# A change to a kernel

A Trainium2 kernel in raw Bass. Each change is traced through the code before it is run; then its result is given, and at the end why.

## The inputs

From the reference program:

~~~python
D_MODEL = 1024
BATCH = 1
SEQ = 512
DEPTH = 1
MEM_LEN = 256
HEAD_DIM = 64
EPS = 1e-6
A_HEADS = 6
A_PATTERNS = ((128, 1), (512, 4), (2048, 16))
N_BUCKETS = 32
REL_MAX_DIST = 2048
B_HEADS = 4
B_KEY_DIM = 64
B_VAL_DIM = 96
B_CHUNK = 64
C_HEADS = 4
N_EXPERTS = 64
TOP_K = 8
N_GROUPS = 8
TOPK_GROUPS = 4
EXPERT_HIDDEN = 256
SHARED_HIDDEN = 256
ROUTED_SCALE = 2.5
MOE_BLOCK = 128
A_WIDTH = A_HEADS * HEAD_DIM
B_QK_WIDTH = B_HEADS * B_KEY_DIM
B_WIDTH = B_HEADS * B_VAL_DIM
C_WIDTH = C_HEADS * HEAD_DIM
N_BRANCHES = 3
IN_SPLITS = (A_WIDTH, A_WIDTH, A_WIDTH, B_QK_WIDTH, B_QK_WIDTH, B_WIDTH, B_WIDTH, C_WIDTH, N_BRANCHES * D_MODEL)
IN_WIDTH = sum(IN_SPLITS)
kernel_name = 'hybrid_dilated_hgrn2_memxattn_moe_block'
_drawn_inputs = setup_inputs
def setup_inputs(seed: int = 0) -> dict:
    key = jax.random.key(seed)
    ks = jax.random.split(key, 24)
    f32 = jnp.float32
    def nrm(k, shape, scale):
        return jax.random.normal(k, shape, f32) * scale
    def gain(k, shape):
        return 1.0 + 0.02 * jax.random.normal(k, shape, f32)
    L = DEPTH
    return {
        'x': nrm(ks[0], (BATCH, SEQ, D_MODEL), 1.0),
        'mem': nrm(ks[1], (BATCH, MEM_LEN, D_MODEL), 1.0),
        'attn_norm_g': gain(ks[2], (L, D_MODEL)),
        'w_in': nrm(ks[3], (L, D_MODEL, IN_WIDTH), D_MODEL ** -0.5),
        'q_norm_a': gain(ks[4], (L, HEAD_DIM)),
        'k_norm_a': gain(ks[5], (L, HEAD_DIM)),
        'rel_bias': nrm(ks[6], (N_BUCKETS, A_HEADS), 0.1),
        'lb_logits': nrm(ks[7], (DEPTH + 1, B_QK_WIDTH), 0.5),
        'out_norm_b': gain(ks[8], (L, B_WIDTH)),
        'mem_norm_g': gain(ks[9], (L, D_MODEL)),
        'w_mem_kv': nrm(ks[10], (L, D_MODEL, 2 * C_WIDTH), D_MODEL ** -0.5),
        'q_norm_c': gain(ks[11], (L, HEAD_DIM)),
        'k_norm_c': gain(ks[12], (L, HEAD_DIM)),
        'w_branch_a': nrm(ks[13], (L, A_WIDTH, D_MODEL), A_WIDTH ** -0.5),
        'w_branch_b': nrm(ks[14], (L, B_WIDTH, D_MODEL), B_WIDTH ** -0.5),
        'w_branch_c': nrm(ks[15], (L, C_WIDTH, D_MODEL), C_WIDTH ** -0.5),
        'w_out': nrm(ks[16], (L, D_MODEL, D_MODEL), D_MODEL ** -0.5),
        'ffn_norm_g': gain(ks[17], (L, D_MODEL)),
        'w_router': nrm(ks[18], (L, D_MODEL, N_EXPERTS), D_MODEL ** -0.5),
        'router_bias': nrm(ks[19], (L, N_EXPERTS), 0.01),
        'w_exp_up': nrm(ks[20], (L, N_EXPERTS, D_MODEL, 2 * EXPERT_HIDDEN), D_MODEL ** -0.5),
        'w_exp_down': nrm(ks[21], (L, N_EXPERTS, EXPERT_HIDDEN, D_MODEL), EXPERT_HIDDEN ** -0.5),
        'w_shared_up': nrm(ks[22], (L, D_MODEL, 2 * SHARED_HIDDEN), D_MODEL ** -0.5),
        'w_shared_down': nrm(ks[23], (L, SHARED_HIDDEN, D_MODEL), SHARED_HIDDEN ** -0.5),
    }
def setup_inputs(seed=0):
    import zlib
    import numpy as np
    out = dict(_drawn_inputs(seed))
    spreads = {}
    factors = {'q_norm_a': 3.409, 'mem_norm_g': 2.954, 'q_norm_c': 3.559}
    for name, (base, spread) in spreads.items():
        noise = np.random.default_rng([zlib.crc32(name.encode()), seed]).standard_normal(out[name].shape)
        drawn = base * np.exp(spread * noise) if base else spread * noise
        out[name] = __import__('jax').numpy.asarray(drawn.astype(out[name].dtype))
    for name, factor in factors.items():
        out[name] = (out[name] * factor).astype(out[name].dtype)
    return out
~~~

## The kernel

This version passes the check below. Parts that the changes do not touch are left out, as marked.

~~~python
from contextlib import ExitStack
import numpy as np
import concourse.bass as bass
from concourse import mybir
F32 = mybir.dt.float32
F32R = mybir.dt.float32r
I32 = mybir.dt.int32
U32 = mybir.dt.uint32
ALU = mybir.AluOpType
ACT = mybir.ActivationFunctionType
AX = mybir.AxisListType
P = 128
D, T, M = 1024, 512, 256
KD, NT, NM = D // P, T // P, M // P
HD = 64
AW, BK, BV, CW = 6 * HD, 4 * HD, 4 * 96, 4 * HD
VD = 96
EPS = 1e-6
LEVELS = 7
E, FH = 64, 256
# ... lines 21 to 23 left out
SPAN = T + P
QA, KA, VA, QB, IB, OG, QC, GATES = 0, 384, 768, 1152, 1664, 2048, 2432, 2688
A_PAIRS, C_PAIRS = 3, 2
# ... lines 27 to 38 stand in the diff
    level = np.where(c >= r, np.bitwise_xor(r, c), 1000)
    square = np.stack([r == c, r + c == P - 1, np.broadcast_to(c, (P, P)), r < c, np.ones((P, P)), level], 1)
    d = T - 1 - np.arange(SPAN)
    times = ((d >= 0) & (d <= 128)).astype(int) + ((d >= 0) & (d % 4 == 0)) + ((d >= 0) & (d % 16 == 0))
    far = 16 + (np.log(np.maximum(d, 1).astype(np.float32) / np.float32(16)) / np.float32(np.log(128.0))
                * np.float32(16)).astype(np.int32)
# ... lines 45 to 52 stand in the diff
    }
def ahead(n, last):
    return min(max(BLOCKS * (TURN - n) - LEAD, 0), BLOCKS) if last else BLOCKS
def view(a, *shape):
    names = "abcd"[:len(shape)]
    return a if len(shape) == 1 else a.rearrange(
        f"p ({' '.join(names)}) -> p {' '.join(names)}", **dict(zip(names[1:], shape[1:])))
def bcast(a, *shape):
    return a.broadcast_to(list(shape))
def build(nc, io, out, const, u_dram, table_dram, debug=None):
    ctx = ExitStack()
    with ctx:
        def sem(name):
# ... lines 66 to 70 left out
        def at(offset, *shape):
            return view(arena[:, offset:offset + int(np.prod(shape))], *shape)
        def take(*shape):
            offset = top[0]
            top[0] += int(np.prod(shape))
            assert top[0] <= words, top[0]
# ... lines 77 to 82 stand in the diff
        x_at = take(NT, D)
        x_tok = at(x_at, NT, D)
        hT_at = take(KD, T)
        bias_at = take(6, T)
        bias = at(bias_at, 6, T)
        ring_at = take(3, KD, T)
        gates_at = take(3 * KD, T)
# ... lines 90 to 94 left out
        ib_at, og_at = take(NT, BV), take(NT, BV)
        ib, og = at(ib_at, NT, BV), at(og_at, NT, BV)
        qc = at(take(NT, CW), NT, CW)
        staging_at = take(2, NT, P)
# ... lines 99 to 101 left out
        logits_at = take(2, T)
# ... lines 103 to 127 left out
        ro = [at(ib_at + n * 256, NT, E) for n in range(16)]
        (score, choice, masked, masked2, picked, weight, place) = ro[0:7]
        router_bias = at(ib_at + 11 * 256, E)
        rs = at(ib_at + 11 * 256 + E, 1024)
        def rounded(name, offset, *shape):
            n = int(np.prod(shape))
            tensor = nc.alloc_sbuf_tensor_at(name, [P, n], F32R, offset=arena_base + 4 * offset)
            return view(tensor[:, 0:n], *shape)
# ... lines 136 to 145 left out
        s_down_w = at(logits_at, 2, D)
        front_raw = [arena[:, ring_at + 2048 * n:ring_at + 2048 * (n + 1)] for n in range(2)]
# ... lines 148 to 168 stand in the diff
        eps = small[:, 298:299]
        ps = [ctx.enter_context(nc.psum_tensor(f"bank{n}", [P, 512], F32)) for n in range(8)]
        c_in = [sem(f"const_in{n}") for n in range(12)]
        x_in = [sem(f"x_in{t}") for t in range(NT)]
        mem_in = sem("mem_in")
        front_in = [sem(f"front_in{s}") for s in range(2)]
        front_high, front_low, front_used = map(sem, ("front_high", "front_low", "front_used"))
        f_done, f_high, f_low, gains_done, gains_out = map(sem, ("f_done", "f_high", "f_low", "gains_done", "gains_out"))
# ... lines 177 to 179 left out
        v_step = sem("v_step")
# ... lines 181 to 188 left out
        qk_done, max_ready, exp_done, pT_done, pT_out, pv_done, y_done = map(
            sem, ("qk_done", "max_ready", "exp_done", "pT_done", "pT_out", "pv_done", "y_done"))
        gate_done, gate_tanh, gate_out = map(sem, ("gate_done", "gate_tanh", "gate_out"))
        x_again, s_down_in = sem("x_again"), sem("s_down_in")
        yT_done, yT_high, yT_low, mix_done, mix_taken, mixed, mixT_high, mixT_low = map(
            sem, ("yT_done", "yT_high", "yT_low", "mix_done", "mix_taken", "mixed", "mixT_high", "mixT_low"))
        x1_done, x1_ready, x1_squared, x1_rooted, u_ready = map(sem, ("x1_done", "x1_ready", "x1_squared", "x1_rooted", "u_ready"))
        u_stored, uT_done, uT_high, uT_low, router_high, router_low = map(
            sem, ("u_stored", "uT_done", "uT_high", "uT_low", "router_high", "router_low"))
        r_done, r_tanh, r_turned, picked_ready, place_done, routed = map(sem, ("r_done", "r_tanh", "r_turned", "picked_ready", "place_done", "routed"))
        s_up, s_tanhed, s_hidden, s_hidT_done, s_hidT_out, s_down, out_ready, out_stored = map(
# ... lines 200 to 211 stand in the diff
        def block_shape(w):
            if w < G0:
# ... lines 214 to 228 left out
        for kind, k in plan:
            if kind == "group":
                units += [(groups[k][0], t) for t in range(tiles_of.get(groups[k][0], NT))]
            elif kind not in ("level", "increments"):
                units.append((kind, k))
        number = {u: n for n, u in enumerate(units)}
# ... lines 235 to 240 stand in the diff
            if w < G0:
                return (unit_done, group_done(w // 2)) if w % 2 else (front_used, w // 2 + 1)
# ... lines 243 to 249 left out
        def _(sp):
            for t in range(NT):
                sp.dma_start(x_tok[:, t, :], io["x"][0, t * P:(t + 1) * P, :]).then_inc(x_in[t], 16)
            for name, r0 in (("attn_norm_g", 0), ("mem_norm_g", 8), ("lb_logits", 20)):
                src = io[name].rearrange("a (k p) -> (a k) p", p=P)
# ... lines 255 to 286 left out
            for h in range(6):
                src = bass.AP(table_dram.tensor, h * SPAN, [[1, P], [1, T]])
# ... lines 289 to 292 left out
            with sp.Fori(0, (B0 - G0) // 2 - 1) as i:
                for q in range(2):
                    sp.wait_ge(front_low, i * 2 + (G0 + q + 1))
                    src = w_in[:, :, bass.ds(i * 512 + (GATES + 256 * (q + 2)), 256)]
                    sp.dma_start(raw_block(G0 + q), src).then_inc(front_in[q], 16)
# ... lines 298 to 300 left out
            sp.wait_ge(max_ready, A_PAIRS * UNITS)
            sp.dma_start(ffn_gain, bcast(io["ffn_norm_g"], P, D)).then_inc(c_in[11], 16)
# ... lines 303 to 309 stand in the diff
                sp.wait_ge(u_ready, t + 1)
                sp.dma_start(u_dram[t * P:(t + 1) * P, :], u_tok[:, t, :]).then_inc(u_stored, 16)
            sp.wait_ge(x1_done, 2 * NT)
# ... lines 313 to 351 left out
        def _(pool):
            pool.memset(eps, EPS).then_inc(c_in[8], 1)
            pool.wait_ge(c_in[8], 1)
            pool.memset(rel[32:33, :], 1.0).then_inc(c_in[8], 1)
            for n, name in enumerate(("q_norm_a", "k_norm_a", "q_norm_c", "k_norm_c")):
                for half in range(2):
                    pool.dma_start(gain_rows[16 + n:17 + n, half * HD:(half + 1) * HD], io[name]).then_inc(c_in[1], 16)
# ... lines 359 to 419 stand in the diff
                return nc.scalar.activation(o, i, ACT.Copy, **kw)
            def high_block(w):
                if w >= S0:
                    act.wait_ge(*((mixed, KD) if w == S0 else (x1_done, 2 * NT)))
# ... lines 424 to 433 left out
            nc.scalar.activation(small[:, 6:10], small[:, 0:4], ACT.Sqrt, bias=eps,
                                 scale=1.0 / D).then_inc(x_rooted, 1)
# ... lines 436 to 585 left out
            for t in range(NT):
# ... lines 587 to 590 left out
                nc.scalar.activation(small[:, 6 + t:7 + t], small[:, t:t + 1], ACT.Sqrt, bias=eps,
                                     scale=1.0 / D).then_inc(x1_rooted, 1)
# ... lines 593 to 599 left out
            nc.scalar.activation(r_sig[0:E, :], ps[4][0:E, :], ACT.Tanh, scale=0.5).then_inc(r_tanh, 1)
            for t in range(NT):
                act.wait_ge(s_up, t + 1)
                nc.scalar.activation(s_hid[:, t, :], ps[t][:, 0:FH], ACT.Tanh, scale=0.5).then_inc(s_tanhed, 1)
            def shared():
                for t in range(NT):
                    act.wait_ge(s_hidT_done, t + 1)
# ... lines 607 to 621 stand in the diff
                act.wait_ge(gT_done, m + 1)
                for half in range(2):
                    copy(gatheredT[:, n % 2, 0, 4 * half:4 * half + 4, :],
                         view(ps[half][:, 0:4 * ROWS], 4, ROWS)).then_inc(gT_high, 1)
            def gate_tanh_of(n, m, used):
                act.wait_ge(block_used, used)
                nc.scalar.activation(e_tanh[0:ROWS, n % 2, :], ps[2 + 3 * (n % 2)][0:ROWS, 0:FH], ACT.Tanh,
                                     scale=0.5).then_inc(tanh_done, 1)
# ... lines 630 to 635 left out
            def expert(n, m, u, round0, start=False, last=False):
                q, blocks = BLOCKS * n + LEAD, ahead(n, last)
                act.wait_ge(hidT_done, m + 1)
                copy(hidT[:, n % 2, 0, :], ps[3][:, 0:2 * ROWS]).then_inc(hidT_high, 1)
                if not start:
                    result(n + 1, m - 1, u + 2)
                for j in range(min(blocks, 2)):
                    high(q + j, u + (LEAD + j), round0)
                if not last or n + 1 < TURN:
                    gate_tanh_of(n + 1, m + 1, u + 4)
                if not last or n + 2 < TURN:
# ... lines 647 to 657 stand in the diff
                high(3, u0 + 3, rounds)
                gate_tanh_of(0, m0, u0 + 2)
                high_tokens(1, m0 + 1)
                high(4, u0 + 4, rounds)
                for n in range(TURN):
                    expert(n, m0 + n, u0 + BLOCKS * n, rounds, start=n == 0)
                with act.Fori(1, E // TURN - 1) as g:
                    for n in range(TURN):
                        expert(n, m0 + (g * TURN + n), u0 + (g * (BLOCKS * TURN) + BLOCKS * n), rounds + g * 2)
                last = E - TURN
                for n in range(TURN):
                    expert(n, m0 + (last + n), u0 + BLOCKS * (last + n), rounds + last // 2, last=True)
                result(TURN - 1, m0 + (E - 1), u0 + BLOCKS * E)
            expert_pass(0, 0, 0, shared)
            fullest = act.value_load(most_i[0:1, 0:1], min_val=0, max_val=T)
# ... lines 673 to 679 stand in the diff
            steps = [0]
            def then(ins):
                steps[0] += 1
                ins.then_inc(v_step, 1)
                dve.wait_ge(v_step, steps[0])
# ... lines 685 to 867 left out
                def then(ins):
                    k[0] += 1
                    ins.then_inc(v_step, 1)
                    dve.wait_ge(v_step, base + k[0])
# ... lines 872 to 965 left out
            def shared_hidden(t):
                dve.wait_ge(s_tanhed, t + 1)
                then(v.scalar_tensor_tensor(s_hid[:, t, :], s_hid[:, t, :], 1.0, ps[t][:, 0:FH], ALU.add, ALU.mult))
                v.scalar_tensor_tensor(s_hid[:, t, :], s_hid[:, t, :], 0.5, ps[t][:, FH:2 * FH], ALU.mult,
                                       ALU.mult).then_inc(s_hidden, 1)
            def shared():
                def take_down(t):
                    for half in range(2):
                        dve.wait_ge(s_down, 2 * t + half + 1)
                        x_v = x_tok[:, t, half * 512:(half + 1) * 512]
                        ins = v.tensor_tensor(x_v, x_v, ps[(2 * t + half) % 4][:, :], ALU.add)
                        if half:
# ... lines 978 to 991 stand in the diff
            best = view(rs[:, 0:256], NT * GROUPS, 8)
            for n in range(NT * GROUPS):
# ... lines 994 to 1026 left out
            v.tensor_scalar(picked, masked2, 2 * MASKED, None, ALU.is_lt).then_inc(picked_ready, 1)
            dve.wait_ge(picked_ready, 1)
            then(v.tensor_tensor(weight, score, picked, ALU.mult))
# ... lines 1030 to 1048 stand in the diff
                v.tensor_tensor(both[:, 1], raw[q % RAW], both[:, 0].bitcast(F32), ALU.subtract).then_inc(low_done, 1)
            def low_tokens(n, m):
                for half in range(2):
                    dve.wait_ge(gT_high, m * 2 + half + 1)
# ... lines 1053 to 1081 stand in the diff
                q, blocks = BLOCKS * n + LEAD, ahead(n, last)
                dve.wait_ge(hidT_high, m + 1)
                parts = hidT[:, n % 2, :, :]
# ... lines 1085 to 1124 stand in the diff
                    expert(n, m0 + n, n, u0 + BLOCKS * n)
                with dve.Fori(1, E // TURN - 1) as g:
                    for n in range(TURN):
                        expert(n, m0 + (g * TURN + n), g * TURN + n, u0 + (g * (BLOCKS * TURN) + BLOCKS * n))
# ... lines 1129 to 1142 stand in the diff
            tr = nc.tensor.transpose
            def products(bank, left, right, first, last):
                for q, (a, b) in enumerate(((0, 0), (1, 0), (0, 1))):
                    ins = mm(bank, left[a], right[b], start=first and q == 0, stop=last and q == 2)
                return ins
            def feature_major(f):
                if f >= 4:
                    pe.wait_ge(f_low, f - 3)
                src, tiles, k = (xn, NT, f) if f < KD else (mem, NM, f - KD)
# ... lines 1152 to 1154 left out
            def group(g, n):
                name, _, width = groups[g]
# ... lines 1157 to 1401 left out
            def shared():
                def turn_hidden(t):
                    pe.wait_ge(s_hidden, t + 1)
                    if t == 0:
                        pe.wait_ge(routed, 1)
                    elif t >= 2:
                        pe.wait_ge(s_hidT_out, t - 1)
                    for f in range(2):
                        last = tr(ps[6 - t % 2][:, f * P:(f + 1) * P], s_hid[:, t, f * P:(f + 1) * P], ident)
# ... lines 1411 to 1437 stand in the diff
                    last = tr(ps[k // 4][:, (k % 4) * ROWS:(k % 4 + 1) * ROWS], gathered[0:ROWS, n % 2, k * P:(k + 1) * P],
                              ident[0:ROWS, 0:ROWS])
                last.then_inc(gT_done, 1)
            def up(n, m, u):
                pe.wait_ge(gT_low, m * 2 + 2)
                for j in range(2):
                    pe.wait_ge(low_done, u + (j + 1))
                    both = split[(BLOCKS * n + j) % SPLIT]
                    for kk in range(4):
                        k = 4 * j + kk
# ... lines 1448 to 1460 stand in the diff
                    transpose_tokens(n + 2, m + 2, turn + (n + 2) // 2)
                pe.wait_ge(low_done, u + 3)
                pe.wait_ge(hidT_low, m + 1)
                if not isinstance(m, int) or m >= 1:
                    pe.wait_ge(y_ready, m)
                both = split[(BLOCKS * n + 2) % SPLIT]
                for half in range(2):
                    for f in range(2):
# ... lines 1469 to 1499 stand in the diff
def kernel(**inputs):
    import concourse.bacc as _bacc
    from concourse.bass_utils import run_bass_kernel_spmd as _run
    nc = _bacc.Bacc("TRN2", target_bir_lowering=False, num_devices=1)
    arrays, io, const = {}, {}, {}
    inputs["w_branches"] = np.concatenate([np.asarray(inputs[f"w_branch_{n}"])[0] for n in "abc"], 0)
    for name in _INS:
        a = np.ascontiguousarray(inputs[name])
        arrays[f"in_{name}_dram"] = a
        io[name] = nc.dram_tensor(f"in_{name}_dram", a.shape, mybir.dt.from_np(a.dtype), kind="ExternalInput").ap()
    for name, a in shape_constants().items():
        arrays[f"const_{name}_dram"] = a
        const[name] = nc.dram_tensor(f"const_{name}_dram", a.shape, mybir.dt.from_np(a.dtype), kind="ExternalInput").ap()
    out = nc.dram_tensor("out_0_dram", (1, T, D), F32, kind="ExternalOutput").ap()
    u_dram = nc.dram_tensor("u_rows", (T, D), F32).ap()
    table_dram = nc.dram_tensor("distance_table", (6, SPAN), F32).ap()
# ... lines 1516 to 1518 left out
~~~

## The check

Each version is built for the chip and then run in the instruction-level simulator with its race detector on. The run must end, and the outputs must be finite and agree with the reference within bounds. A version can fail by a data race, a semaphore race, a deadlock, NaN or inf, wrong values, a read of memory that it has not written, or a refusal by the build. The simulator fills memory that was never written with NaN and refuses most reads of bytes that still belong to an earlier tile.

## Change 1, to the kernel above

~~~diff
--- before.py
+++ after.py
@@ -27,12 +27,17 @@
 UNITS = 2 * NT
 EARLY = 3 * KD - (A_PAIRS + C_PAIRS) * UNITS // 2
 ROWS = 96
+DMA_ENGINES = 16
+SHARE = ROWS // DMA_ENGINES
 PASSES = -(-T // ROWS)
 TURN = 4
 BLOCKS = 3
 RAW, SPLIT = 6, 6
 LEAD = 5
 NO_TOKEN = 4096.0
+PER = P // DMA_ENGINES
+SETS = E // PER
+TO_INT = 12582912.0
 def shape_constants():
     i = np.arange(P)
     r, c = i[:, None], i[None, :]
@@ -45,8 +50,14 @@
     bucket = np.where(d < 16, d, np.minimum(far, 31))
     hot = (bucket[None, :] == np.arange(32)[:, None]) & (times > 0)[None, :]
     last = np.where(times > 0, np.log(np.maximum(times, 1)), MASKED)
-    tokens = np.stack([i + P * t - NO_TOKEN for t in range(NT)], 1)
+    tokens = np.stack([i + P * t - NO_TOKEN for t in range(NT) for _ in range(SETS)], 1)
+    engine, turn, share = np.arange(DMA_ENGINES), np.arange(TURN), np.arange(SHARE)
+    dealt_to = (engine[None, :] - turn[:, None] * (DMA_ENGINES // TURN)) % DMA_ENGINES
+    own = i[:, None] // DMA_ENGINES == np.arange(P // DMA_ENGINES)[None, :]
+    fold = np.arange(ROWS)[None, None, :] == (i[:, None] % DMA_ENGINES * SHARE + share[None, :])[:, :, None]
+    deal = np.concatenate([fold.reshape(P, SHARE * ROWS), np.broadcast_to(dealt_to.reshape(1, -1), (P, TURN * DMA_ENGINES)), own], 1)
     return {
+        "deal": np.ascontiguousarray(deal, dtype=np.float32),
         "square": np.ascontiguousarray(square, dtype=np.float32),
         "bucket": np.concatenate([hot, last[None, :]], 0).astype(np.float32),
         "tokens": np.ascontiguousarray(tokens, dtype=np.float32),
@@ -77,6 +88,8 @@
             return offset
         square = at(take(6, P), 6, P)
         ident, flip, counting, before, ones, level = (square[:, n, :] for n in range(6))
+        index = at(take(E), E).bitcast(U32)
+        slot_w = at(take(E), E)
         gains = at(take(32), 32)
         lb = at(take(8), 8)
         small = at(take(320), 320)
@@ -148,21 +161,29 @@
         front_split = [rounded(f"front_split{n}", ring_at + 4096 * (n + 1), 2, 2048) for n in range(2)]
         s_up_split = [rounded(f"s_up_split{n}", o, 2, 2048) for n, o in enumerate((gates_at + 8192, gates_at))]
         r_sig = at(ib_at + 2 * 256, T)
-        route_in = rounded("route_in", ib_at + 7 * 256, NT, E, 4)
+        w_high = rounded("w_high", ib_at + 7 * 256, NT, E)
+        w_low = ro[8]
+        p_hi, p_lo = ro[2], ro[3]
+        deal_in = at(bias_at + 2048, SHARE * ROWS + TURN * DMA_ENGINES + PER)
+        fold = rounded("fold", logits_at + 2048, SHARE, ROWS)
+        deal_more = at(logits_at + 2048 + SHARE * ROWS, TURN * DMA_ENGINES + PER)
+        dealt_to = view(deal_more[:, 0:TURN * DMA_ENGINES], TURN, DMA_ENGINES)
+        own = deal_more[:, TURN * DMA_ENGINES:TURN * DMA_ENGINES + PER]
+        lo_hot = rounded("lo_hot", gates_at + 4096, NT, E, DMA_ENGINES)
+        half_words = 2 * SETS * SHARE * 3 * PER
+        hi_hot = [rounded(f"hi_hot{h}", o, 2 * SETS, SHARE * 3, PER)
+                  for h, o in enumerate((bias_at, staging_at + 2 * D - half_words))]
+        own_part = rounded("own_part", ib_at, SHARE, 3, E)
         raw = [at(ring_at + 2048 * n, 4, 512) for n in (2, 3, 4, 5, 0, 1)]
         split = [rounded(f"split{n}", o, 2, 4, 512) for n, o in
                  enumerate((gates_at, gates_at + 4096, gates_at + 8192, hT_at, ka_at, x_at))]
         gathered = at(staging_at, 2, D)
         y_out = at(logits_at, 2, D)
-        select = rounded("select", logits_at + 2048, 2, NT, ROWS)
         gatheredT = rounded("gatheredT", bias_at, 2, 2, KD, ROWS)
-        hidT = rounded("hidT", logits_at + 2048 + 2 * NT * ROWS, 2, 2, 2 * ROWS)
+        hidT = rounded("hidT", logits_at + 2048 + 768, 2, 2, 2 * ROWS)
         hid = at(qa_at, 2, FH)
         e_tanh = at(qa_at + 512, 2, FH)
         e_act = at(qa_at + 1024, 2, FH)
-        index = small[:, 300:304].bitcast(U32)
-        add_index = small[:, 292:296].bitcast(U32)
-        slot_w = small[:, 304:308]
         most = small[:, 308:309]
         most_i = small[:, 309:310].bitcast(I32)
         rel = small[:, 312:318]
@@ -200,12 +221,13 @@
             sem, ("s_up", "s_tanhed", "s_hidden", "s_hidT_done", "s_hidT_out", "s_down", "out_ready", "out_stored"))
         raw_in = [sem(f"raw_in{s}") for s in range(RAW)]
         high_done, low_done, block_used = sem("high_done"), sem("low_done"), sem("block_used")
-        sel_ready, route_done, index_ready = map(sem, ("sel_ready", "route_done", "index_ready"))
+        place_split, hot_ready, set_done, own_ready, folded, index_ready = map(
+            sem, ("place_split", "hot_ready", "set_done", "own_ready", "folded", "index_ready"))
         gather_in = [sem(f"gather_in{n}") for n in range(2)]
         gT_done, gT_high, gT_low = map(sem, ("gT_done", "gT_high", "gT_low"))
         tanh_done, act_ready, hid_ready, hidT_done, hidT_high, hidT_low = map(
             sem, ("tanh_done", "act_ready", "hid_ready", "hidT_done", "hidT_high", "hidT_low"))
-        y_ready, added, cleared = map(sem, ("y_ready", "added", "cleared"))
+        y_ready, added = map(sem, ("y_ready", "added"))
         groups = [("qf", QB, 512), ("qa", QA, AW), ("ka", KA, AW), ("va", VA, AW), ("ib", IB, BV), ("og", OG, BV),
                   ("kv", None, 2 * CW), ("qc", QC, CW)]
         G0, B0, O0, S0 = 16, 28, 32, 36
@@ -235,6 +257,10 @@
         token_major = {"qa": (qa, AW), "ka": (ka, AW), "va": (va, AW), "ib": (ib, BV), "og": (og, BV), "qc": (qc, CW)}
         def group_done(g):
             return number[groups[g][0], tiles_of.get(groups[g][0], NT) - 1] + 1
+        def one(e):
+            return slice(e, e + 1) if isinstance(e, int) else bass.ds(e, 1)
+        def set_bank(g):
+            return ps[(4, 7, 5)[g // 3]], 144 * (g % 3)
         def score_at(c, h):
             return (c // 2 * 2 + h % 2) * 4 + c % 2 * 2 + h // 2
         def used(w):
@@ -303,7 +329,8 @@
             sp.dma_start(x_tok[:, :, :], io["x"][0].rearrange("(t p) d -> p t d", p=P)).then_inc(x_again, 16)
             sp.wait_ge(yT_done, KD)
             sp.dma_start(router_bias, bcast(io["router_bias"], P, E)).then_inc(c_in[9], 16)
-            sp.dma_start(rs[:, 616:620], const["tokens"]).then_inc(c_in[9], 16)
+            sp.dma_start(rs[:, 616:616 + NT * SETS], const["tokens"]).then_inc(c_in[9], 16)
+            sp.dma_start(deal_in, const["deal"]).then_inc(c_in[9], 16)
             for w in range(O0, S0 + 2):
                 load_block(w)
             for t in range(NT):
@@ -359,61 +386,51 @@
             pool.dma_start(rel[0:32, :], io["rel_bias"]).then_inc(c_in[5], 16)
             pool.dma_start(bucket[0:33, :], const["bucket"]).then_inc(c_in[6], 16)
             pool.dma_start(out_norm, bcast(io["out_norm_b"], P, BV)).then_inc(c_in[7], 16)
-            pool.wait_ge(y_done, (A_PAIRS + C_PAIRS) * UNITS)
-            pool.wait_ge(x1_done, 2 * NT)
-            pool.memset(gathered[:, :, :], 0.0).then_inc(cleared, 1)
             bound = pool.to_reg(T - 1)
-            count = pool.alloc_register("experts_done")
+            out_rows = out.rearrange("a t d -> (a t) d")
+            turn = pool.alloc_register("passes_done")
             target = pool.alloc_register("wait_value")
-            out_rows = out.rearrange("a t d -> (a t) d")
-            def wait_count(semaphore, scale, plus):
-                pool.reg_mul(target, count, scale) if scale != 1 else pool.reg_mov(target, count)
-                pool.reg_add(target, target, plus)
-                pool.wait_ge(cleared, 1)
-                pool.wait_ge(semaphore, target)
-            def gather(n, ahead):
-                wait_count(index_ready, 1, ahead + 1)
-                if ahead >= 2:
-                    wait_count(gT_done, 1, ahead - 1)
-                pool.indirect_dma_start(gathered[0:ROWS, n % 2, :], None, u_dram,
-                                        bass.IndirectOffsetOnAxis(ap=index[0:ROWS, n % 4:n % 4 + 1], axis=0),
-                                        bounds_check=bound, oob_is_err=False).then_inc(gather_in[n % 2], 16)
-            def scatter(n, first=False):
-                wait_count(y_ready, 1, 1)
-                if not first:
-                    wait_count(added, 16, 0)
-                pool.indirect_dma_start(out_rows, bass.IndirectOffsetOnAxis(ap=add_index[0:ROWS, n % 4:n % 4 + 1], axis=0),
-                                        y_out[0:ROWS, n % 2, :], None, bounds_check=bound, oob_is_err=False,
+            def wait_pass(semaphore, r, scale, plus):
+                if isinstance(r, int):
+                    pool.wait_ge(semaphore, plus)
+                else:
+                    pool.reg_mul(target, turn, scale)
+                    pool.reg_add(target, target, plus)
+                    pool.wait_ge(index_ready, 1)
+                    pool.wait_ge(semaphore, target)
+            def gather(e, r):
+                if e >= 2:
+                    wait_pass(gT_done, r, E, e - 1)
+                pool.indirect_dma_start(gathered[0:ROWS, e % 2, :], None, u_dram,
+                                        bass.IndirectOffsetOnAxis(ap=index[0:ROWS, e:e + 1], axis=0),
+                                        bounds_check=bound, oob_is_err=False).then_inc(gather_in[e % 2], 16)
+            def scatter(e, r):
+                wait_pass(y_ready, r, E, e + 1)
+                if not isinstance(r, int) or e >= 1:
+                    wait_pass(added, r, 16 * E, 16 * e)
+                pool.indirect_dma_start(out_rows, bass.IndirectOffsetOnAxis(ap=index[0:ROWS, e:e + 1], axis=0),
+                                        y_out[0:ROWS, e % 2, :], None, bounds_check=bound, oob_is_err=False,
                                         compute_op=ALU.add).then_inc(added, 16)
-                pool.reg_add(count, count, 1)
-            def expert_pass(first):
-                gather(0, 0)
-                gather(1, 1)
-                gather(2, 2)
-                for n in range(TURN):
-                    gather(n + 3, 3)
-                    if first and n == 0:
+            def expert_pass(r):
+                wait_pass(index_ready, r, 1, 1)
+                for e in range(3):
+                    gather(e, r)
+                for e in range(E):
+                    if e + 3 < E:
+                        gather(e + 3, r)
+                    if isinstance(r, int) and e == 0:
                         pool.wait_ge(out_stored, 16 * NT)
-                    scatter(n, first and n == 0)
-                with pool.Fori(1, E // TURN - 1):
-                    for n in range(TURN):
-                        gather(n + 3, 3)
-                        scatter(n)
-                for n in range(TURN):
-                    if n + 3 < TURN:
-                        gather(n + 3, 3)
-                    scatter(n)
-            pool.reg_mov(count, 0)
-            pool.wait_ge(cleared, 1)
+                    scatter(e, r)
+                wait_pass(added, r, 16 * E, 16 * E)
             pool.wait_ge(u_stored, 16 * NT)
-            expert_pass(True)
+            expert_pass(0)
+            pool.reg_mov(turn, 0)
             fullest = pool.value_load(most_i[0:1, 0:1], min_val=0, max_val=T)
-            pool.wait_ge(added, 16 * E)
             with pool.If(fullest > ROWS):
                 with pool.Fori(1, PASSES) as r:
                     with pool.If(fullest > r * ROWS):
-                        expert_pass(False)
-                        wait_count(added, 16, 0)
+                        pool.reg_add(turn, turn, 1)
+                        expert_pass(r)
         @block.scalar
         def _(act):
             def copy(o, i, **kw):
@@ -607,15 +624,16 @@
                     if t >= 2:
                         act.wait_ge(s_down, 2 * (t - 1))
                     copy(s_hidT[t % 2], ps[6 - t % 2][:, 0:2 * P]).then_inc(s_hidT_out, 1)
-                    if t < 2:
-                        high(t, t, 0)
+                    if t == 0:
+                        high(0, 0, 0)
+                    elif t == 2:
+                        act.wait_ge(set_done, 1)
+                        high(1, 1, 0)
             def high(q, u, round0):
                 if isinstance(u, int) and u < SPLIT:
                     free = ((s_up, NT), (u_stored, 16 * NT), (s_up, NT), (s_up, NT), (s_up, NT),
                             (out_stored, 16 * NT))[u]
                     act.wait_ge(*free)
-                    if u == 1:
-                        act.wait_ge(uT_done, NT)
                 act.wait_ge(raw_in[q % RAW], round0 * 16 + 16 * (q // RAW + 1))
                 copy(split[q % SPLIT][:, 0], raw[q % RAW]).then_inc(high_done, 1)
             def high_tokens(n, m):
@@ -647,11 +665,12 @@
                     high_tokens(n + 2, m + 2)
                 if blocks > 2:
                     high(q + 2, u + (LEAD + 2), round0)
-            def expert_pass(m0, u0, rounds, between=None):
+            def expert_pass(m0, u0, rounds, between=None, r=0):
                 if between:
                     between()
                 else:
                     high(0, u0, rounds)
+                    act.wait_ge(set_done, r + 1)
                     high(1, u0 + 1, rounds)
                 high_tokens(0, m0)
                 high(2, u0 + 2, rounds)
@@ -673,7 +692,7 @@
             with act.If(fullest > ROWS):
                 with act.Fori(1, PASSES) as r:
                     with act.If(fullest > r * ROWS):
-                        expert_pass(r * E, r * (BLOCKS * E), r * (E // 2))
+                        expert_pass(r * E, r * (BLOCKS * E), r * (E // 2), r=r)
         @block.vector
         def _(dve):
             v = nc.vector
@@ -978,14 +997,18 @@
                             ins.then_inc(out_ready, 1)
                         else:
                             then(ins)
-                for t in range(NT):
-                    if t < 2:
-                        low(t, t)
-                    if t > 0:
-                        take_down(t - 1)
-                take_down(NT - 1)
+                take_down(0)
+                own_parts(0)
+                low(0, 0)
+                read_deal(0)
+                take_down(1)
+                low(1, 1)
+                take_down(2)
+                take_down(3)
+            dve.wait_ge(c_in[9], 48)
+            v.tensor_copy(fold, view(deal_in[:, 0:SHARE * ROWS], SHARE, ROWS))
+            v.tensor_copy(deal_more, deal_in[:, SHARE * ROWS:SHARE * ROWS + TURN * DMA_ENGINES + PER])
             dve.wait_ge(r_turned, 1)
-            dve.wait_ge(c_in[9], 32)
             r_ps = view(ps[5][:, 0:NT * E], NT, E)
             then(v.tensor_scalar(score, r_ps, 0.5, 0.5, ALU.mult, ALU.add))
             then(v.tensor_tensor(choice, score, bcast(router_bias[:, None, :], P, NT, E), ALU.add))
@@ -1030,19 +1053,53 @@
             then(v.tensor_reduce(rs[:, 608:612], weight, AX.X, ALU.add))
             then(v.reciprocal(rs[:, 612:616], rs[:, 608:612]))
             then(v.tensor_scalar(rs[:, 612:616], rs[:, 612:616], ROUTED_SCALE, None, ALU.mult))
-            then(v.memset(route_in.bitcast(F32), 0.0))
-            for t in range(NT):
-                v.tensor_scalar(route_in[:, t, :, 0], picked[:, t, :], 0.0, rs[:, 616 + t:617 + t], ALU.mult, ALU.add)
+            for t in range(NT):
                 last = v.tensor_scalar(weight[:, t, :], weight[:, t, :], rs[:, 612 + t:613 + t], 0.5, ALU.mult, ALU.mult)
             then(last)
-            then(v.tensor_copy(route_in[:, :, :, 1], weight))
-            then(v.tensor_tensor(route_in[:, :, :, 2], weight, route_in[:, :, :, 1].bitcast(F32), ALU.subtract))
+            then(v.tensor_copy(w_high, weight))
+            then(v.tensor_tensor(w_low, weight, w_high.bitcast(F32), ALU.subtract))
             dve.wait_ge(place_done, 1)
             p_v = view(ps[4][:, 256:256 + NT * E], NT, E)
             then(v.scalar_tensor_tensor(place, p_v, 1.0, picked, ALU.add, ALU.mult))
-            then(v.tensor_scalar(place, place, -1.0, None, ALU.add))
             then(v.tensor_reduce(most, ps[5][:, 256:256 + E], AX.X, ALU.max))
             v.tensor_copy(most_i, most).then_inc(routed, 1)
+            def split_place(r, shift):
+                def split_step(n, ins):
+                    ins.then_inc(place_split, 1)
+                    dve.wait_ge(place_split, r * 5 + n)
+                split_step(1, v.tensor_scalar(place, place, shift, None, ALU.add))
+                split_step(2, v.tensor_scalar(p_hi, place, 1.0 / DMA_ENGINES, -15.0 / 32.0, ALU.mult, ALU.add))
+                split_step(3, v.tensor_scalar(p_hi, p_hi, TO_INT, None, ALU.add))
+                split_step(4, v.tensor_scalar(p_hi, p_hi, -TO_INT, None, ALU.add))
+                split_step(5, v.scalar_tensor_tensor(p_lo, p_hi, -float(DMA_ENGINES), place, ALU.mult, ALU.add))
+            def engine_hot(t):
+                to = bcast(dealt_to[:, None, :, :], P, E // TURN, TURN, DMA_ENGINES)
+                lo = bcast(p_lo[:, t, :].rearrange("p (g n) -> p g n", n=TURN)[:, :, :, None], P, E // TURN, TURN, DMA_ENGINES)
+                v.tensor_tensor(lo_hot[:, t].rearrange("p (g n) s -> p g n s", n=TURN), to, lo, ALU.is_equal)
+            def share_hot(h):
+                def pair(a):
+                    return a[:, 2 * h:2 * h + 2, :].rearrange("p t (g e) -> p (t g) e", e=PER)
+                tokens = bcast(rs[:, 616 + 2 * SETS * h:616 + 2 * SETS * (h + 1), None], P, 2 * SETS, PER)
+                for k in range(SHARE):
+                    v.scalar_tensor_tensor(hi_hot[h][:, :, 3 * k, :], pair(p_hi), float(k), tokens, ALU.is_equal, ALU.mult)
+                    v.scalar_tensor_tensor(hi_hot[h][:, :, 3 * k + 1, :], pair(p_hi), float(k), pair(w_high.bitcast(F32)), ALU.is_equal,
+                                           ALU.mult)
+                    last = v.scalar_tensor_tensor(hi_hot[h][:, :, 3 * k + 2, :], pair(p_hi), float(k), pair(w_low), ALU.is_equal, ALU.mult)
+                last.then_inc(hot_ready, 1)
+            def own_parts(r):
+                dve.wait_ge(set_done, r + 1)
+                for g, sets in ((0, 3), (3, 3), (6, 2)):
+                    bank, c0 = set_bank(g)
+                    src = view(bank[:, c0:c0 + sets * 144], sets, SHARE * 3, PER)
+                    dst = own_part.rearrange("p k v (g e) -> p g (k v) e", e=PER)[:, g:g + sets]
+                    last = v.tensor_tensor(dst, src, bcast(own[:, None, None, :], P, sets, SHARE * 3, PER), ALU.mult)
+                last.then_inc(own_ready, 1)
+            def read_deal(r):
+                dve.wait_ge(folded, r + 1)
+                if not isinstance(r, int):
+                    dve.wait_ge(added, r * (16 * E))
+                v.tensor_reduce(slot_w[0:ROWS, :], ps[7][0:ROWS, E:3 * E].rearrange("p (v e) -> p e v", v=2), AX.X, ALU.add)
+                v.tensor_scalar(index[0:ROWS, :], ps[7][0:ROWS, 0:E], NO_TOKEN, None, ALU.add).then_inc(index_ready, 1)
             def low(q, u):
                 dve.wait_ge(high_done, u + 1)
                 both = split[q % SPLIT]
@@ -1053,29 +1110,14 @@
                     parts = gatheredT[:, n % 2, :, 4 * half:4 * half + 4, :]
                     v.tensor_tensor(parts[:, 1], view(ps[half][:, 0:4 * ROWS], 4, ROWS), parts[:, 0].bitcast(F32),
                                     ALU.subtract).then_inc(gT_low, 1)
-            def read_route(n, m):
-                dve.wait_ge(route_done, m + 1)
-                if not isinstance(m, int) or m >= 4:
-                    dve.wait_ge(gT_done, m - 3)
-                v.tensor_reduce(slot_w[0:ROWS, n % 4:n % 4 + 1], ps[7][0:ROWS, 1:3], AX.X, ALU.add)
-                v.tensor_scalar(index[0:ROWS, n % 4:n % 4 + 1], ps[7][0:ROWS, 0:1], NO_TOKEN, None,
-                                ALU.add).then_inc(index_ready, 1)
-            def choose(n, m, e):
-                if not isinstance(m, int) or m >= 2:
-                    dve.wait_ge(route_done, m - 1)
-                v.tensor_tensor(select[:, n % 2, :, :], bcast(counting[:, None, 0:ROWS], P, NT, ROWS),
-                                bcast(place[:, :, bass.ds(e, 1)], P, NT, ROWS), ALU.is_equal).then_inc(sel_ready, 1)
-            def hidden(n, m):
+            def hidden(n, m, e):
                 bank = ps[2 + 3 * (n % 2)]
                 dve.wait_ge(tanh_done, m + 1)
                 v.scalar_tensor_tensor(e_act[0:ROWS, n % 2, :], e_tanh[0:ROWS, n % 2, :], 1.0, bank[0:ROWS, 0:FH], ALU.add,
                                        ALU.mult).then_inc(act_ready, 1)
-                if not isinstance(m, int) or m >= 4:
-                    dve.wait_ge(added, m * 16 - 48)
-                v.tensor_copy(add_index[0:ROWS, n % 4:n % 4 + 1], index[0:ROWS, n % 4:n % 4 + 1])
                 dve.wait_ge(act_ready, m + 1)
                 v.scalar_tensor_tensor(hid[0:ROWS, n % 2, :].rearrange("p (k f) -> p f k", k=2),
-                                       e_act[0:ROWS, n % 2, :].rearrange("p (f k) -> p f k", k=2), slot_w[0:ROWS, n % 4:n % 4 + 1],
+                                       e_act[0:ROWS, n % 2, :].rearrange("p (f k) -> p f k", k=2), slot_w[0:ROWS, one(e)],
                                        bank[0:ROWS, FH:2 * FH].rearrange("p (f k) -> p f k", k=2), ALU.mult,
                                        ALU.mult).then_inc(hid_ready, 1)
             def expert(n, m, e, u, last=False):
@@ -1085,40 +1127,45 @@
                 v.tensor_tensor(parts[:, 1], ps[3][:, 0:2 * ROWS], parts[:, 0].bitcast(F32), ALU.subtract).then_inc(hidT_low, 1)
                 if blocks > 0:
                     low(q, u + LEAD)
-                if not last or n + 3 < TURN:
-                    read_route(n + 3, m + 3)
-                if not last:
-                    choose(n + 4, m + 4, e + 4)
                 if blocks > 1:
                     low(q + 1, u + (LEAD + 1))
                 if not last or n + 1 < TURN:
-                    hidden(n + 1, m + 1)
+                    hidden(n + 1, m + 1, e + 1)
                 if not last or n + 2 < TURN:
                     low_tokens(n + 2, m + 2)
                 if blocks > 2:
                     low(q + 2, u + (LEAD + 2))
-            def expert_pass(m0, u0, between=None):
-                choose(0, m0, 0)
-                choose(1, m0 + 1, 1)
-                if between:
+            def expert_pass(m0, u0, r=0):
+                if isinstance(r, int):
+                    split_place(0, -1.0)
+                    dve.wait_ge(u_stored, 16 * NT)
+                    dve.wait_ge(uT_done, NT)
+                    engine_hot(0)
+                    engine_hot(1)
                     shared_hidden(0)
                     shared_hidden(1)
-                read_route(0, m0)
-                read_route(1, m0 + 1)
-                choose(2, m0 + 2, 2)
-                if between:
+                    engine_hot(2)
+                    engine_hot(3)
                     shared_hidden(2)
+                    share_hot(0)
                     shared_hidden(3)
-                    between()
+                    share_hot(1)
+                    shared()
                 else:
+                    split_place(r, -float(ROWS))
+                    dve.wait_ge(block_used, r * (BLOCKS * E))
+                    for t in range(NT):
+                        engine_hot(t)
+                    share_hot(0)
+                    share_hot(1)
+                    own_parts(r)
+                    read_deal(r)
                     low(0, u0)
                     low(1, u0 + 1)
                 low_tokens(0, m0)
-                read_route(2, m0 + 2)
-                choose(3, m0 + 3, 3)
                 low(2, u0 + 2)
                 low(3, u0 + 3)
-                hidden(0, m0)
+                hidden(0, m0, 0)
                 low_tokens(1, m0 + 1)
                 low(4, u0 + 4)
                 for n in range(TURN):
@@ -1129,14 +1176,12 @@
                 last = E - TURN
                 for n in range(TURN):
                     expert(n, m0 + (last + n), last + n, u0 + BLOCKS * (last + n), True)
-            expert_pass(0, 0, shared)
+            expert_pass(0, 0)
             fullest = dve.value_load(most_i[0:1, 0:1], min_val=0, max_val=T)
             with dve.If(fullest > ROWS):
                 with dve.Fori(1, PASSES) as r:
                     with dve.If(fullest > r * ROWS):
-                        v.tensor_scalar(place, place, -float(ROWS), None, ALU.add).then_inc(v_step, 1)
-                        dve.wait_ge(v_step, r + steps[0])
-                        expert_pass(r * E, r * (BLOCKS * E))
+                        expert_pass(r * E, r * (BLOCKS * E), r)
         @block.tensor
         def _(pe):
             mm = nc.tensor.matmul
@@ -1411,27 +1456,42 @@
                     last.then_inc(s_hidT_done, 1)
                 pe.wait_ge(s_down_in, 16)
                 turn_hidden(0)
-                pe.wait_ge(s_hidden, NT)
                 for t in range(NT):
                     if t + 1 < NT:
                         turn_hidden(t + 1)
                     pe.wait_ge(s_hidT_out, t + 1)
-                    if t >= 2:
+                    if t < 2:
+                        pe.wait_ge(s_hidden, 2 * t + 2)
+                    else:
                         pe.wait_ge(out_ready, t - 1)
                     for half in range(2):
                         for f in range(2):
                             last = mm(ps[(2 * t + half) % 4][:, :], s_hidT[t % 2][:, f * P:(f + 1) * P],
                                       s_down_w[:, f, half * 512:(half + 1) * 512], start=f == 0, stop=f == 1)
                         last.then_inc(s_down, 1)
+                    if t == 0:
+                        deal_sets(0)
+                    elif t == 1:
+                        deal_fold(0)
                 pe.wait_ge(out_ready, NT)
-            def route(n, m, e):
-                pe.wait_ge(sel_ready, m + 1)
-                if not isinstance(m, int) or m >= 1:
-                    pe.wait_ge(index_ready, m)
-                for t in range(NT):
-                    last = mm(ps[7][0:ROWS, 0:4], select[:, n % 2, t, :],
-                              route_in[:, t, bass.ds(e, 1), :].rearrange("p a b -> p (a b)"), start=t == 0, stop=t == NT - 1)
-                last.then_inc(route_done, 1)
+            def deal_sets(r):
+                pe.wait_ge(hot_ready, r * 2 + 2)
+                if isinstance(r, int):
+                    pe.wait_ge(s_hidT_out, 2)
+                else:
+                    pe.wait_ge(y_ready, r * E)
+                for g in range(SETS):
+                    bank, c0 = set_bank(g)
+                    for t in range(NT):
+                        last = mm(bank[:, c0:c0 + 144], lo_hot[:, t, PER * g:PER * (g + 1), :].rearrange("p e s -> p (e s)"),
+                                  hi_hot[t // 2][:, t % 2 * SETS + g].rearrange("p k e -> p (k e)"), start=t == 0, stop=t == NT - 1)
+                last.then_inc(set_done, 1)
+            def deal_fold(r):
+                pe.wait_ge(own_ready, r + 1)
+                for k in range(SHARE):
+                    last = mm(ps[7][0:ROWS, 0:3 * E], fold[:, k, :], own_part[:, k].rearrange("p v e -> p (v e)"),
+                              start=k == 0, stop=k == SHARE - 1)
+                last.then_inc(folded, 1)
             def transpose_tokens(n, m, turn):
                 pe.wait_ge(gather_in[n % 2], turn * 16 + 16)
                 for k in range(KD):
@@ -1448,13 +1508,11 @@
                         last = products(ps[2 + 3 * (n % 2)][0:ROWS, :], [gatheredT[:, n % 2, part, k, :] for part in range(2)],
                                         [both[:, part, kk, :] for part in range(2)], k == 0, k == KD - 1)
                     last.then_inc(block_used, 1)
-            def expert(n, m, e, u, turn, last_turn=False):
+            def expert(n, m, u, turn, last_turn=False):
                 pe.wait_ge(hid_ready, m + 1)
                 for f in range(2):
                     last = tr(ps[3][:, f * ROWS:(f + 1) * ROWS], hid[0:ROWS, n % 2, f * P:(f + 1) * P], ident[0:ROWS, 0:ROWS])
                 last.then_inc(hidT_done, 1)
-                if not last_turn or n + 3 < TURN:
-                    route(n + 3, m + 3, e + 3)
                 if not last_turn or n + 1 < TURN:
                     up(n + 1, m + 1, u + BLOCKS)
                 if not last_turn or n + 2 < TURN:
@@ -1469,31 +1527,30 @@
                         last = products(ps[4 + 2 * half][0:ROWS, :], [hidT[:, n % 2, part, f * ROWS:(f + 1) * ROWS] for part in range(2)],
                                         [both[:, part, 2 * f + half, :] for part in range(2)], f == 0, f == 1)
                 last.then_inc(block_used, 1)
-            def expert_pass(m0, u0, pair0, between=None):
-                route(0, m0, 0)
-                route(1, m0 + 1, 1)
-                if between:
+            def expert_pass(m0, u0, pair0, r=0):
+                if isinstance(r, int):
                     shared_up(NT - 1)
-                    between()
+                    shared()
+                else:
+                    deal_sets(r)
+                    deal_fold(r)
                 transpose_tokens(0, m0, pair0)
-                route(2, m0 + 2, 2)
                 up(0, m0, u0)
                 transpose_tokens(1, m0 + 1, pair0)
                 for n in range(TURN):
-                    expert(n, m0 + n, n, u0 + BLOCKS * n, pair0)
+                    expert(n, m0 + n, u0 + BLOCKS * n, pair0)
                 with pe.Fori(1, E // TURN - 1) as g:
                     for n in range(TURN):
-                        expert(n, m0 + (g * TURN + n), g * TURN + n, u0 + (g * (BLOCKS * TURN) + BLOCKS * n),
-                               pair0 + g * (TURN // 2))
+                        expert(n, m0 + (g * TURN + n), u0 + (g * (BLOCKS * TURN) + BLOCKS * n), pair0 + g * (TURN // 2))
                 last = E - TURN
                 for n in range(TURN):
-                    expert(n, m0 + (last + n), last + n, u0 + BLOCKS * (last + n), pair0 + last // 2, True)
-            expert_pass(0, 0, 0, shared)
+                    expert(n, m0 + (last + n), u0 + BLOCKS * (last + n), pair0 + last // 2, True)
+            expert_pass(0, 0, 0)
             fullest = pe.value_load(most_i[0:1, 0:1], min_val=0, max_val=T)
             with pe.If(fullest > ROWS):
                 with pe.Fori(1, PASSES) as r:
                     with pe.If(fullest > r * ROWS):
-                        expert_pass(r * E, r * (BLOCKS * E), r * (E // 2))
+                        expert_pass(r * E, r * (BLOCKS * E), r * (E // 2), r)
 _INS = ['x', 'mem', 'attn_norm_g', 'w_in', 'q_norm_a', 'k_norm_a', 'rel_bias', 'lb_logits', 'out_norm_b',
         'mem_norm_g', 'w_mem_kv', 'q_norm_c', 'k_norm_c', 'w_branches', 'w_out',
         'ffn_norm_g', 'w_router', 'router_bias', 'w_exp_up', 'w_exp_down', 'w_shared_up', 'w_shared_down']
~~~

### Trace

1. Hunks in order.
- Constants: `DMA_ENGINES=16`, `SHARE=6`, `PER=8`, `SETS=8`, `TO_INT`. `tokens` widens to [P,32]; `deal` is new, 576+64+8 = 648 columns.
- Arena: `index` and `slot_w` take 64 words each. `w_high`, `w_low`, `p_hi`, `p_lo`, `deal_in`, `fold`, `deal_more`, `lo_hot`, `hi_hot` and `own_part` are overlays; `route_in`, `select` and `add_index` go.
- Semaphores: `place_split, hot_ready, set_done, own_ready, folded` arrive; `sel_ready, route_done, cleared` go.
- Sync queue: `c_in[9]` gets a third DMA.
- Pool: the memset of `gathered` goes, and the passes are unrolled over 64 experts.
- Scalar: `high(1)` moves behind `set_done`.
- Vector: `split_place`, `engine_hot`, `share_hot`, `own_parts`, `read_deal` replace `choose` and `read_route`.
- Tensor: `deal_sets` (banks 4, 7, 5) and `deal_fold` (bank 7) replace `route`.

2. Is the slot split right? Place 0 gives 0-0.46875, rounded to 0; 15 gives 0.46875, so 0; 16 gives 0.53125, so 1; 95 gives 5.46875, so 5. Adding 12582912 leaves unit spacing, so the add rounds to an integer. An unpicked token has place -1, giving -0.53125, `p_hi` -1, which matches no k in 0..5. Place 96 gives 6, also unmatched. In a later pass `place` drops by 96. Correct.

3. Does each token reach one slot? `engine_hot` compares `(s-4n)%16` with `p_lo`, so s = (lo+4n)%16, a bijection. `deal_sets` output partition is e_local*16+s and its column is (3k+v)*8+e'. `own` keeps e' = p//16. `fold` sends (p%16, k) to row 6s+k, covering 0..95 once. Columns of the last product are v*64+e: token, high weight, low weight. `read_deal` reads 0:64 and 64:192 accordingly. Tokens -4096..-3585 are exact integers and the weight keeps its high and low parts. An empty slot yields index 4096, above `bound` 511. Values hold.

4. Overlays against each other, in words. `lo_hot` is gates+4096..8192, which is `split[1]`. `hi_hot[0]` is bias+0..2304, crossing `deal_in` at 2048..2696. The vector engine copies `deal_in` into `fold` and `deal_more` well before `share_hot(0)`, with many completion waits between. `fold`+`deal_more` are 648 words below `hidT`, which starts 768 on. `own_part` is ib+0..1152 over `p_hi`, `p_lo` and the head of `picked`. It is written after `set_done`, so after both hot sets are finished, and `p_hi`, `p_lo` are recomputed each pass. `place` at 1536, `w_high` at 1792 and `w_low` at 2048 survive.

5. `hi_hot[1]` starts at staging-256. `ib` 1536 + `og` 1536 + `qc` 1024 put staging at ib+4096, so it reaches ib+3840. `rs` runs 2880..3904, so it crosses only `rs[960:1024]`. The printed uses of `rs` end at 648. Whether hidden lines use `rs[620:648]` is not shown.

6. Does removing the memset expose unwritten rows of `gathered`? Out-of-bounds indices leave rows unwritten by the gather. `hi_hot[1]` covers staging..staging+2048, all of `gathered`, and `share_hot(1)` writes planes 3k, 3k+1, 3k+2 for k=0..5, every one of the 18, on 128 partitions. The leftovers are finite tokens or weights. `slot_w` of an empty slot is 0, so `hid` is 0, and the scatter skips index 4096. The memory is written before the first gather, which waits `index_ready` 1, itself after `folded`, `own_ready`, `set_done`. No NaN arises there.

7. Does `lo_hot` overwrite `u_tok` or an early `split[1]`? The vector engine waits `u_stored` 64 and `uT_done` 4, the same conditions previously required for block 1. The scalar engine runs `act.wait_ge(set_done, 1)` before `high(1, 1, 0)`. `s_up_split` lies at gates+0 and gates+8192, disjoint. Closed.

8. First pass for a deadlock. PE: `turn_hidden(0)` after `routed`, then `turn_hidden(1)`, `s_hidT_out` 1, `s_hidden` 2, down into banks 0,1, then `deal_sets(0)` on `hot_ready` 2 and `s_hidT_out` 2. Vector reaches the second `hot_ready` before any `take_down`, needing only `s_tanhed` 4. Scalar copies t=0, runs `high(0)`, copies t=1. Then PE `turn_hidden(2)`, down into banks 2,3 after `s_hidden` 4, and `deal_fold(0)` on `own_ready` 1. Vector: `take_down(0)` (`s_down` 2), `own_parts(0)`, `low(0,0)`, `read_deal(0)`, `take_down(1)` (`s_down` 4), `low(1,1)` on `high_done` 2, which scalar gives after copying t=2. PE t=2 needs `out_ready` 1 and t=3 needs 2, both supplied. No cycle.

9. PSUM. `turn_hidden(1)` writes bank 5; `s_hidT_out` 2 proves it read before the sets land. `turn_hidden(3)` rewrites bank 5 at t=2, after `deal_fold(0)` waited `own_ready`. Bank 7 is rewritten by the fold after the same wait. Offsets 0, 144, 288 end at 432 of 512. Groups in one bank are sequential and closed, so the start flag's bank-wide clearing, which the Trainium skill describes under PSUM, harms no open sum. Down for t=0 overwrites banks 0,1 only after `s_hidden` 2, for t=1 banks 2,3 after 4.

10. Pass r=1. `split_place` waits 6..10 on `place_split`, continuing from 5. Vector waits `block_used` 192 before rewriting `lo_hot`, `hi_hot[0]` (under `gatheredT`) and `hi_hot[1]` (under `gathered`). PE waits `hot_ready` 4 and `y_ready` 64, so bank 4 is evacuated; bank 5 was drained before the last `hid_ready`. `read_deal` waits `added` 1024, so no scatter still reads `index`. Scalar waits `set_done` 2 before `high(1)`. Consistent.

11. Pool counts. With `turn`=1: `index_ready` 2, gather(2) waits `gT_done` 65, scatter(0) waits `y_ready` 65 and `added` 1024. In pass 0 gather(e) waits e-1, and scatter(e) waits `added` 16e. Each gather semaphore alternates, and gather(e+2) follows the transpose of e, so two DMAs on one semaphore never overlap a pending wait. `index` is now stable for a whole pass, so dropping `add_index` costs nothing.

12. Operands. `c_in[9]` reaches 48 and 48 is awaited. Stationary is 128 columns, moving 144 or 192. `own_parts` uses one PSUM input. `slot_w[0:ROWS, one(e)]` is a pointer scalar at a register offset in the loop; nothing shown forbids it. Whether `deal_in` after `yT_done`, or `fold` before `r_turned`, meets a hidden occupant rests on left-out lines.

13. Forecast. The riskiest new access is `gathered` without its memset, closed by `share_hot(1)` filling those words and by `index_ready`. Next is `lo_hot` under `split[1]`, closed by `act.wait_ge(set_done, r + 1)`. No fault follows from the printed lines; remaining risk lies in hidden overlays and the builder. A pass is expected.

Verdict before the run: it passes the check (chance of passing: 79 in 100).

### Result

The version passed the check. It also gave the right result on a Trainium2 chip.

## Why change 1 passed

A near version failed with a data race:

~~~text
PsumBankConflict: PSUM bank conflict (core 0): PE WRITE(bank5) and the earlier Activation READ(bank5) both use PSUM bank 5, partitions 0-31, and nothing orders them: the earlier instruction is Activation instruction #286 and engine PE is only synchronized with Activation instructions through #284.
Prior Instruction I-2288 : ACT Activation wait:S[s_hidT_done]>=2 out=[dt.float32@arena_set+38376:[[53200, 128], [1, 256]]] in=[dt.float32@bank5_set:[[512, 128], [1, 256]], 0, 1, 0] func=ActivationFunctionType.Copy  update:S[s_hidT_out]++1
[cut]
~~~

From that version to this one:

~~~diff
--- before.py
+++ after.py
@@ -261,5 +261,5 @@
             return slice(e, e + 1) if isinstance(e, int) else bass.ds(e, 1)
         def set_bank(g):
-            return ((ps[4], 144 * g), (ps[7], 144 * (g - 3)), (ps[6 - g % 2], 256))[min(g // 3, 2)]
+            return ps[(4, 7, 5)[g // 3]], 144 * (g % 3)
         def score_at(c, h):
             return (c // 2 * 2 + h % 2) * 4 + c % 2 * 2 + h // 2
@@ -1089,5 +1089,5 @@
             def own_parts(r):
                 dve.wait_ge(set_done, r + 1)
-                for g, sets in ((0, 3), (3, 3), (6, 1), (7, 1)):
+                for g, sets in ((0, 3), (3, 3), (6, 2)):
                     bank, c0 = set_bank(g)
                     src = view(bank[:, c0:c0 + sets * 144], sets, SHARE * 3, PER)
@@ -1477,5 +1477,7 @@
             def deal_sets(r):
                 pe.wait_ge(hot_ready, r * 2 + 2)
-                if not isinstance(r, int):
+                if isinstance(r, int):
+                    pe.wait_ge(s_hidT_out, 2)
+                else:
                     pe.wait_ge(y_ready, r * E)
                 for g in range(SETS):
~~~

The place where the near version broke is PSUM bank 5. In `shared()`, `turn_hidden(1)` writes `ps[6 - t % 2]`, which is `ps[5]`. Scalar copies its columns 0 to 255 to `s_hidT[1]`. At t = 0, after the down product, PE runs `deal_sets(0)`, whose sets 6 and 7 go to `ps[5]` at columns 0 and 144. The line that orders them is `pe.wait_ge(s_hidT_out, 2)`: the second increment comes from that copy.

The near version lacked this wait in the first pass. It sent set 6 to `ps[6]` and set 7 to `ps[5]`, both at column 256. Set 6 was covered by `pe.wait_ge(s_hidT_out, t + 1)` with t = 0, set 7 was not. The message names this pair: an Activation Copy of 256 columns of bank 5, waiting `s_hidT_done` >= 2 and raising `s_hidT_out`, against a PE write of bank 5. Columns 256 to 399 were disjoint from the copy, but the deciding rule, in the Trainium skill under PSUM, is bank × quadrant, not address. The checker's message agrees.

Afterwards `turn_hidden(3)` reuses bank 5 only behind `pe.wait_ge(own_ready, r + 1)`, when the vector engine has read the sets.

The trace in hindsight. Step 9 decided it: it tied the reuse of bank 5 to `s_hidT_out` 2 and the later rewrite to `own_ready`. Step 13 named the missing memset of `gathered` and `lo_hot` under `split[1]` as the riskiest accesses and left this bank out, though step 6 closes the first soundly.

Two steps have a false detail. Step 12 says "Stationary is 128 columns". That holds for `lo_hot` (8 × 16 = 128); the fold's `fold[:, k, :]` has `ROWS` = 96. Step 8 says that the vector engine reaches the second `hot_ready` "needing only `s_tanhed` 4". It also waits there for `u_stored` 64 and `uT_done` 4, as step 7 itself says; its finding of no cycle is not contradicted by the run.

Steps 5 and 12 left hidden occupants of `rs[620:648]`, `deal_in` and `fold` open, and step 12 the register-offset scalar `slot_w[0:ROWS, one(e)]`. The build accepted the operand, and no conflict showed in the simulator run or in the chip's result. Step 10's later pass needs `fullest > ROWS`; no printed result shows that it ran.

To carry over. When matmuls are moved in time into a PSUM bank that another engine is still copying from, check for a wait that shows that copy complete before the first write; disjoint columns of the bank do not help.
